# Hybrid gated sequence mixer followed by a sixteen-expert mixture-of-experts layer

A Trainium2 kernel in Tile, and a series of changes to it. Each change is traced through the code, then its result is given.

The kernel modulates and normalises a context and a token block, projects them by split high and low matmuls, runs an S5 scan and further mixers, merges their gated branches, and then applies a sixteen-expert layer. Most weights stream by `nc.sync.dma_start` through `ring` (four slots) and, in the expert part, also through `ring2` (twelve slots); `eload` picks the pool from `nload[0] % 16`. The expert loop takes eight pairs of experts: `gather` builds one-hot matrices and gathered inputs, `up_part` and `down_part` run the two weight stages, and `scatter_half` adds the result to `acc`. Tokens beyond `CAP` = 64 per expert go through `extra(1)` to `extra(3)` inside `tc.If` blocks, whose gathers use the single tiles held in `keep`. Semaphores are generated from tile accesses, and `manual_schedule` keeps the code's order on the four listed engines.

## The inputs

The reference program's inputs, by name, type and shape:

~~~text
x: float32 [1, 256, 1024]
c: float32 [1, 1024]
ctx: float32 [1, 256, 1024]
c_ctx: float32 [1024]
w_mod: float32 [1, 1024, 6144]
b_mod: float32 [1, 6144]
norm_mix_g: float32 [1, 1024]
norm_ffn_g: float32 [1, 1024]
w_in: float32 [1, 1024, 6176]
s5_lam_re: float32 [1, 2, 16, 64]
s5_lam_im: float32 [1, 2, 16, 64]
s5_log_step: float32 [1, 2, 16]
s5_b_re: float32 [1, 16, 64, 16]
s5_b_im: float32 [1, 16, 64, 16]
s5_c_re: float32 [1, 16, 16, 64]
s5_c_im: float32 [1, 16, 16, 64]
s5_d: float32 [1, 256]
s5_glu_w: float32 [1, 256, 256]
s5_glu_b: float32 [1, 256]
gla_gate_up: float32 [1, 2, 16, 256]
gla_gate_b: float32 [1, 2, 256]
gla_norm_g: float32 [1, 128]
hgrn_lower: float32 [1, 256]
hgrn_norm_g: float32 [1, 64]
w_branch_s5: float32 [1, 256, 1024]
w_branch_gla: float32 [1, 512, 1024]
w_branch_hgrn: float32 [1, 256, 1024]
w_out: float32 [1, 1024, 1024]
router_w: float32 [1024, 16]
router_b: float32 [16]
moe_w_up: float32 [1, 16, 1024, 1024]
moe_w_down: float32 [1, 16, 512, 1024]
final_norm_g: float32 [1024]
~~~

## The kernel

This version passes the check below. Parts that the changes do not touch are left out, as marked.

~~~python
import math
from contextlib import ExitStack
import concourse.bass as bass
import concourse.tile as tile
from concourse import mybir
from concourse._compat import with_exitstack
F32 = mybir.dt.float32
F32R = mybir.dt.float32r
BF16 = mybir.dt.bfloat16
I32 = mybir.dt.int32
U32 = mybir.dt.uint32
U8 = mybir.dt.uint8
AF = mybir.ActivationFunctionType
OP = mybir.AluOpType
AX = mybir.AxisListType
PSUM = bass.MemoryType.PSUM
D = 1024
KD = D // 128
NT = 256
NX = 256
EPS = 1e-6
TINY = 1e-20
NEG = 1e30
HP = 4000
NE = 16
CAP = 64
LV = (1, 2, 4, 8, 16, 32, 64)
# ... lines 28 to 30 left out
def tile_hybrid(ctx: ExitStack, tc: tile.TileContext, I, out, dbg=None):
    nc = tc.nc
    V, G, S, P = nc.vector, nc.gpsimd, nc.scalar, nc.tensor
    dbg = dbg or {}
    def pool(name, bufs=1, **kw):
        return tc.tile_pool(name=name, bufs=bufs, reuse_waits="tile", **kw)
    const = ctx.enter_context(pool("const"))
    psum = ctx.enter_context(pool("psum", bufs=8, space=PSUM))
    ring = ctx.enter_context(pool("ring", bufs=4))
    def bank(shape=(128, 512), dt=F32, tag="ps"):
        return psum.tile(list(shape), dt, name="ps", tag=tag, bufs=3 if tag == "pj" else 5)
    def dump(name, ap):
        if name in dbg:
            nc.sync.dma_start(dbg[name], ap)
    def tt(out, a, b, op, eng=None):
        (eng or V).tensor_tensor(out=out, in0=a, in1=b, op=op)
    ident = const.tile([128, 128], F32)
# ... lines 48 to 50 left out
    idx = const.tile([128, 128], I32)
    G.iota(idx, pattern=[[1, 128]], base=0, channel_multiplier=0)
    idp = const.tile([128, 128], I32)
    G.iota(idp, pattern=[[0, 128]], base=0, channel_multiplier=1)
    xr = const.tile([128, 128], I32)
    tt(xr, idx, idp, OP.bitwise_xor)
    masks = const.tile([128, len(LV), 128], U8)
    ge = const.tile([128, 128], F32)
# ... lines 59 to 61 left out
    zeros = const.tile([128, 256], F32)
    G.memset(zeros, 0.0)
    mhalf = const.tile([128, 8], F32)
    G.memset(mhalf, -0.5)
    headsel = const.tile([128, 2], F32)
    G.memset(headsel, 0.0)
    G.memset(headsel[0:64, 0:1], 1.0)
    G.memset(headsel[64:128, 1:2], 1.0)
    s5x, early, setup = ExitStack(), ExitStack(), ExitStack()
    s5p = s5x.enter_context(pool("s5", side="right"))
    ep = early.enter_context(pool("early", side="right"))
    tp_ = setup.enter_context(pool("setup", side="right"))
    rows = ep.tile([128, 128], F32)
    r0 = 0
    off = {}
    def add_rows(name, n):
        nonlocal r0
        ap = I[name]
        src = bass.AP(tensor=ap.tensor, offset=ap.offset, ap=[[128, n], [1, 128]])
        nc.scalar.dma_start(rows[r0:r0 + n, :], src)
        off[name] = r0
        r0 += n
# ... lines 84 to 87 left out
    ls = ep.tile([16, 2], F32)
# ... lines 89 to 91 left out
    vt = const.tile([128, 128], F32)
    V.tensor_copy(vt[:, 0:r0], vt_ps[:, 0:r0])
    def col(name, n=None):
        o = off[name]
        return vt[:, o:o + (n or 1)]
    xin = {}
    for part, nm in ((0, "ctx"), (1, "x")):
        for i in range(2):
            t = ep.tile([128, D], F32, name="xin", tag="xin", bufs=4)
            nc.sync.dma_start(t, I[nm][0, 128 * i:128 * i + 128, :])
            xin[part, i] = t
    def wload(src, shape):
        t = ring.tile([128, 2048], F32, name="w", tag="w")
        v = t
        if len(shape) == 2:
            v = t[:].rearrange("p (a b) -> p a b", a=shape[0])
        nc.sync.dma_start(v, src)
        return v
    w_mod = I["w_mod"][0]
    def load_wmod(g):
        return [wload(w_mod[128 * k:128 * k + 128, 2048 * g:2048 * g + 2048], (2048,)) for k in range(KD)]
    w_in = I["w_in"][0].rearrange("(k p) f -> p k f", p=128)
    def load_win(c0):
        return wload(w_in[:, :, c0:c0 + 256], (KD, 256))
    hp0 = ExitStack()
    hp0.enter_context(tc.high_priority(offset=HP))
    sgc = ep.tile([128, 16], F32)
    S.activation(sgc, vt[:, 0:16], AF.Sigmoid)
    sc = const.tile([128, KD, 32], F32)
# ... lines 121 to 123 left out
    mT = const.tile([128, 48, 2], F32)
    mrow = {}
    def modulation(g, wts, pool_, tag="mr"):
        ps = bank()
        for k in range(KD):
            for jj in range(4):
                P.matmul(ps[32 * jj:32 * jj + 32, :], sc[:, k, :], wts[k][:, 512 * jj:512 * jj + 512],
                         start=(k == 0), stop=(k == KD - 1))
        mr = pool_.tile([128, 512], F32, name="mr", tag=tag)
        S.activation(mr, ps, AF.Copy)
        mrow[g] = mr
        tp = bank()
        for i in range(4):
            P.transpose(tp[:, 128 * i:128 * i + 128], mr[:, 128 * i:128 * i + 128], ident)
        tt(mT[:, 16 * g:16 * g + 16, :].rearrange("p (j i) r -> p j i r", i=4),
           tp[:].rearrange("p (i j r) -> p j i r", i=4, j=4)[:, :, :, 0:2],
           vt[:, off["b_mod"] + 16 * g:off["b_mod"] + 16 * g + 16].rearrange("p (j i) -> p j i", i=4)
           [:, :, :, None].to_broadcast([128, 4, 4, 2]), OP.add)
    wm0 = load_wmod(0)
    hp0.close()
    lb = const.tile([128, 4], F32)
    hl = col("hgrn_lower", 2)
    hd = ep.tile([128, 2], F32)
    tt(hd, hl, hl, OP.subtract)
    he = ep.tile([128, 2], F32)
    S.activation(he, hd, AF.Exp)
    hr = ep.tile([128, 2], F32)
    V.reciprocal(hr, he)
    hp = ep.tile([128, 2], F32)
    tt(hp, he, hr, OP.mult)
    tt(lb[:, 0:2], hp, hp, OP.subtract)
    V.tensor_scalar(lb[:, 2:4], lb[:, 0:2], -1.0, 1.0, op0=OP.mult, op1=OP.add)
    dtr = tp_.tile([16, 128], F32)
# ... lines 157 to 159 left out
    sm = s5p.tile([128, 56, 16], F32)
    n_sm = [0]
    def small():
        n_sm[0] += 1
        return sm[:, n_sm[0] - 1, :]
    dt, al, th, mag = small(), small(), small(), small()
    lre, lim = col("s5_lam_re", 16), col("s5_lam_im", 16)
    V.tensor_copy(dt, dt_ps[:, 0:16])
    tt(al, lre, dt, OP.mult)
    tt(th, lim, dt, OP.mult)
    S.activation(mag, al, AF.Exp)
    MAGIC = 12582912.0
    C1, C2, C3 = 6.28125, 1.9350051879882812e-3, 3.0199160501e-7
    PI_C = 3.1415925
    def trig(dst, shift_turn, shift):
        kk, rr = small(), small()
        V.tensor_scalar(kk, th, 1.0 / (2 * math.pi), shift_turn, op0=OP.mult, op1=OP.add)
        V.tensor_scalar(kk, kk, MAGIC, None, op0=OP.add)
        V.tensor_scalar(kk, kk, -MAGIC, None, op0=OP.add)
        V.scalar_tensor_tensor(rr, kk, -C1, th, op0=OP.mult, op1=OP.add)
        V.scalar_tensor_tensor(rr, kk, -C2, rr, op0=OP.mult, op1=OP.add)
        V.scalar_tensor_tensor(rr, kk, -C3, rr, op0=OP.mult, op1=OP.add)
        if shift:
            V.tensor_scalar(rr, rr, shift, None, op0=OP.add)
        V.tensor_scalar(rr, rr, PI_C, -PI_C, op0=OP.min, op1=OP.max)
        S.activation(dst, rr, AF.Sin)
# ... lines 186 to 192 left out
    def cmul(or_, oi, xr_, xi, yr, yi, a, b, e1=None, e2=None):
        e1, e2 = e1 or V, e2 or V
        tt(a, xr_, yr, OP.mult, e1)
        tt(b, xi, yi, OP.mult, e1)
        tt(or_, a, b, OP.subtract, e1)
        tt(a, xr_, yi, OP.mult, e2)
        tt(b, xi, yr, OP.mult, e2)
        tt(oi, a, b, OP.add, e2)
# ... lines 201 to 219 left out
    tt(t2, nr, lim, OP.mult)
    tt(t1, t1, t2, OP.subtract)
    tt(fi, t1, den, OP.mult)
    b_nat = tp_.tile([128, 2, 8, 16], F32)
    c_ps = bank()
    for ri, (bn, cn) in enumerate((("s5_b_re", "s5_c_re"), ("s5_b_im", "s5_c_im"))):
        nc.scalar.dma_start(b_nat[:, ri], I[bn][0].rearrange("(a g) p h -> (g p) a h", g=2))
        c_nat = tp_.tile([16, 8, 128], F32, name="c_nat", tag="c_nat")
# ... lines 228 to 231 left out
    C = s5p.tile([128, 2, 8, 16], F32)
# ... lines 233 to 235 left out
    def dp(t):
        return t.rearrange("p (d a) -> p d a", d=2)[:, :, :, None].to_broadcast([128, 2, 8, 16])
    def bd(t):
        return t[:, None, :, :].to_broadcast([128, 2, 8, 16])
    w1 = tp_.tile([128, 2, 8, 16], F32)
    w2 = tp_.tile([128, 2, 8, 16], F32)
    w3 = tp_.tile([128, 2, 8, 16], F32)
    w4 = tp_.tile([128, 2, 8, 16], F32)
    bb = tp_.tile([128, 2, 2, 8, 16], F32)
    tt(w1, dp(fr), bd(b_nat[:, 0]), OP.mult)
    tt(w2, dp(fi), bd(b_nat[:, 1]), OP.mult)
    tt(bb[:, 0], w1, w2, OP.subtract)
    tt(w3, dp(fr), bd(b_nat[:, 1]), OP.mult, G)
    tt(w4, dp(fi), bd(b_nat[:, 0]), OP.mult, G)
    tt(bb[:, 1], w3, w4, OP.add, G)
    def big():
        return s5p.tile([128, 2, 8, 2, 128], F32, name="big", tag="big", bufs=3)
# ... lines 253 to 256 left out
    def jg(t, d, ri, j, g):
        return t[64 * g:64 * g + 64, d, :, ri, 32 * j + 16 * g:32 * j + 16 * g + 16]
    for n in range(4):
        if n == 0:
            for d in range(2):
                j = 3 if d == 0 else 0
                for g in range(2):
                    r = slice(64 * g, 64 * g + 64)
# ... lines 265 to 271 left out
        for d in range(2):
            j = 3 - n if d == 0 else n
            for g in range(2):
                r = slice(64 * g, 64 * g + 64)
                tt(jg(wsrc, d, 0, j, g), w1[r, d], w2[r, d], OP.subtract)
                tt(jg(wsrc, d, 1, j, g), w3[r, d], w4[r, d], OP.add, G)
    for n in range(1, 5):
# ... lines 279 to 282 left out
        for d in range(2):
            i = n - 1 if d == 0 else 4 - n
            for g in range(2):
                r = slice(64 * g, 64 * g + 64)
                tt(jg(vT, d, 0, i, g), w1[r, d], w2[r, d], OP.add)
                tt(jg(vT, d, 1, i, g), w3[r, d], w4[r, d], OP.subtract, G)
    cpad = tp_.tile([128, 8, 2, 32], F32)
    G.memset(cpad, 0.0)
# ... lines 291 to 293 left out
    R = s5p.tile([128, 2, 16, 64], F32)
# ... lines 295 to 303 left out
    ra = tp_.tile([128, 16, 32], F32)
    rb_ = tp_.tile([128, 16, 32], F32)
# ... lines 306 to 318 left out
    cf = s5p.tile([128, 2, 8, 64], F32)
# ... lines 320 to 323 left out
    for d in range(2):
        for a0 in range(0, 8, 2):
            ps = bank()
            for a in range(2):
                for ri in range(2):
                    o = (a * 2 + ri) * 128
                    P.transpose(ps[:, o:o + 128], wsrc[:, d, a0 + a, ri, :], ident)
            S.activation(wT[:, d, a0:a0 + 2].rearrange("p a r q -> p (a r q)"), ps, AF.Copy)
    e_ps = bank()
    for d in range(2):
# ... lines 334 to 338 left out
    tT = s5p.tile([128, 8, 4, 32], F32)
    d0 = tp_.tile([32, 8, 32], F32)
    S.activation(d0, ev[96:128, 0], AF.Copy)
    tt(d0, d0, ev[0:32, 1], OP.add)
    for j in range(4):
        rj = slice(32 * j, 32 * j + 32)
        V.tensor_copy(tT[rj, :, j, :], d0)
        for i in range(4):
            if i > j:
                S.activation(tT[rj, :, i, :], ev[32 * (3 - (i - j)):32 * (3 - (i - j)) + 32, 0], AF.Copy)
            elif i < j:
                S.activation(tT[rj, :, i, :], ev[32 * (j - i):32 * (j - i) + 32, 1], AF.Copy)
    hp = ExitStack()
    hp.enter_context(tc.high_priority(offset=HP))
    modulation(0, wm0, ep)
    gm = col("norm_mix_g", 8)
    Amix = const.tile([128, 2, 8], F32)
    for r in range(2):
        V.scalar_tensor_tensor(Amix[:, r], mT[:, 8:16, r], 1.0, gm, op0=OP.add, op1=OP.mult)
    def rstd_of(src, n, m, pool_, scr):
        ss = pool_.tile([128, m], F32, name="ss", tag="ss", bufs=2)
        for i in range(m):
            S.activation(scr, src(i), AF.Square, accum_out=ss[:, i:i + 1])
        t = pool_.tile([128, m], F32, name="sst", tag="sst", bufs=2)
        V.tensor_scalar(t, ss, 1.0 / n, EPS, op0=OP.mult, op1=OP.add)
        r = pool_.tile([128, m], F32, name="rs", tag="rs", bufs=2)
        tt(r, t, mhalf[:, 0:m], OP.pow, G)
        return r
    mid = ExitStack()
    up = mid.enter_context(pool("u"))
    uh = up.tile([128, KD, 512], F32R)
    ul = up.tile([128, KD, 512], F32R)
    for part in range(2):
        scr = ep.tile([128, D], F32, name="scr", tag="scr")
        rs = rstd_of(lambda i: xin[part, i], D, 2, const, scr)
        for i in range(2):
# ... lines 375 to 377 left out
            for q in range(2):
# ... lines 379 to 381 left out
                ut = ep.tile([128, 4, 128], F32, name="ut", tag="ut", bufs=2)
                r = 1 - part
                for k in range(4):
                    kk = q * 4 + k
                    V.tensor_scalar(ut[:, k, :], ps[:, 128 * k:128 * k + 128], Amix[:, r, kk:kk + 1],
                                    mT[:, kk, r:r + 1], op0=OP.mult, op1=OP.add)
                hs = uh[:, q * 4:q * 4 + 4, t0:t0 + 128]
                S.activation(hs, ut, AF.Copy)
                tt(ul[:, q * 4:q * 4 + 4, t0:t0 + 128], ut, hs.bitcast(F32), OP.subtract, G)
    hp.close()
    setup.close()
    early.close()
    spp = mid.enter_context(pool("split"))
    def split(src, shape):
        with tc.high_priority(offset=HP):
            h = spp.tile(list(shape), F32R, name="wh", tag="wh", bufs=2)
            S.activation(h, src, AF.Copy)
            l = spp.tile(list(shape), F32R, name="wl", tag="wl", bufs=2)
            tt(l, src, h[:].bitcast(F32), OP.subtract)
        return h, l
    def proj(wt, j, t0=0, t1=512):
        h, l = split(wt[:, :, 128 * j:128 * j + 128], (128, KD, 128))
        ps = bank(tag="pj")
        o = ps[:, 0:t1 - t0]
        for k in range(KD):
            P.matmul(o, h[:, k, :], uh[:, k, t0:t1], start=(k == 0), stop=False)
            P.matmul(o, h[:, k, :], ul[:, k, t0:t1], start=False, stop=False)
            P.matmul(o, l[:, k, :], uh[:, k, t0:t1], start=False, stop=(k == KD - 1))
        return o
    inp = mid.enter_context(pool("inp"))
    us = s5p.tile([128, 2, 512], F32)
    U = s5p.tile([128, 8, 128], F32)
    w = load_win(C_S5)
    for ct in range(2):
        ps = proj(w, ct)
        S.activation(us[:, ct, :], ps, AF.Copy)
        for j in range(4):
            for pl in range(4):
                (V if pl % 2 else G).tensor_copy(U[32 * j:32 * j + 32, ct * 4 + pl, :],
                                                 us[32 * pl:32 * pl + 32, ct, j::4])
    yh, yl = {}, {}
    def put_y(k, j, y, t):
        yh[k], yl[k] = t[:, j, 0, :], t[:, j, 1, :]
        S.activation(yh[k], y, AF.Copy)
        tt(yl[k], y, yh[k].bitcast(F32), OP.subtract)
    Y = big()
    Yv = Y[:].rearrange("p d a r q -> p (d a r q)").rearrange("p (d r t a c) -> p d r t a c", d=2, r=2, t=2, a=8)
    tmp = [s5p.tile([128, 4, 2, 64], F32, name=f"rt{i}") for i in range(4)]
    for d in range(2):
        for ph in range(2):
# ... lines 432 to 446 left out
            yi = Yv[:, d, 1, :, ph * 4:ph * 4 + 4, :].rearrange("p t a c -> p a t c")
            tt(yr, tmp[0], tmp[1], OP.add if d == 0 else OP.subtract, G)
            tt(yi, tmp[2], tmp[3], OP.subtract if d == 0 else OP.add, G)
    Xb = big()
    X = Xb[:].rearrange("p d a r q -> p (d a r q)")[:, 0:2080].rearrange("p (d r a c) -> p d r a c", d=2, r=2, a=8)
    def rev(ap, n):
        return bass.AP(tensor=ap.tensor, offset=ap.offset + n - 1, ap=[list(ap.ap[0]), [-1, n]])
    def run_scan(d, ri, t):
        y = Yv[:, d, ri, t].rearrange("p a c -> p (a c)")
        c_ = cf[:, d].rearrange("p a c -> p (a c)")
        if d == 0:
            V.tensor_tensor_scan(y, c_, y, 0.0, OP.mult, OP.add)
        else:
            V.tensor_tensor_scan(rev(y, 512), rev(c_, 512), rev(y, 512), 0.0, OP.mult, OP.add)
    i1 = s5p.tile([128, 8], F32)
    i2 = s5p.tile([128, 8], F32)
    yi0 = s5p.tile([128, 2, 8], F32)
    for d in range(2):
# ... lines 465 to 467 left out
        if d == 0:
            fr_, fi_ = Yv[:, 0, 0, 0, :, 63], Yv[:, 0, 1, 0, :, 63]
            cmul(X[:, 0, 0, :, 0], X[:, 0, 1, :, 0], fr_, fi_, R[:, 0, dsl, 63], R[:, 1, dsl, 63], i1, i2)
            cmul(yi0[:, 0], yi0[:, 1], X[:, 0, 0, :, 0], X[:, 0, 1, :, 0], e4r[:, dsl], e4i[:, dsl], i1, i2)
        else:
            fr_, fi_ = Yv[:, 1, 0, 0, :, 0], Yv[:, 1, 1, 0, :, 0]
            V.tensor_copy(X[:, 1, 0, :, 64], fr_)
            V.tensor_copy(X[:, 1, 1, :, 64], fi_)
            cmul(yi0[:, 0], yi0[:, 1], fr_, fi_, e64r[:, dsl], e64i[:, dsl], i1, i2)
        e = 0 if d == 0 else 63
        for ri in range(2):
            tt(i1, yi0[:, ri], mag4[:, dsl], OP.mult)
# ... lines 480 to 482 left out
        rs_ = R[:, 1, dsl, :]
        o = 1 if d == 0 else 0
        f = [t[:].rearrange("p a t c -> p (a t) c") for t in tmp]
        tt(f[0], Yv[:, d, 0, 1], rc, OP.mult)
# ... lines 487 to 489 left out
        if d == 0:
            tt(X[:, d, 0, :, o:o + 64], f[0], f[1], OP.subtract)
            tt(X[:, d, 1, :, o:o + 64], f[2], f[3], OP.add, G)
        else:
            tt(X[:, d, 0, :, o:o + 64], f[0], f[1], OP.add)
            tt(X[:, d, 1, :, o:o + 64], f[3], f[2], OP.subtract, G)
    y_ps = bank()
    for a in range(8):
        o = y_ps[:, 64 * a:64 * a + 64]
        P.matmul(o, tT[:, a].rearrange("p i q -> p (i q)"), U[:, a, 64:128], start=True, stop=False)
        for d in range(2):
            for ri in range(2):
                P.matmul(o, vT[:, d, a, ri, :], X[:, d, ri, a, d:d + 64], start=False, stop=(d == 1 and ri == 1))
    ys = s5p.tile([128, 2, 256], F32, name="ys", tag="rt0")
    ypv = y_ps[:].rearrange("p (t a c) -> p t a c", t=2, a=4)
    for i in range(4):
        for pl in range(4):
            S.activation(ys[32 * pl:32 * pl + 32, :, i::4], ypv[32 * i:32 * i + 32, :, pl, :], AF.Copy)
    for ct in range(2):
        V.scalar_tensor_tensor(ys[:, ct, :], us[:, ct, 256:512], vt[:, off["s5_d"] + ct:off["s5_d"] + ct + 1],
                               ys[:, ct, :], op0=OP.mult, op1=OP.add)
    sq = s5p.tile([128, 2, 256], F32, name="sq", tag="rt1")
    S.activation(sq, ys, AF.Square)
    V.tensor_scalar(sq, sq, 0.044715, 1.0, op0=OP.mult, op1=OP.add)
    tt(sq, sq, ys, OP.mult)
    S.activation(sq, sq, AF.Sigmoid, scale=2.0 * math.sqrt(2.0 / math.pi))
    tt(ys, ys, sq, OP.mult)
    glw = s5p.tile([128, 2, 256], F32)
    nc.sync.dma_start(glw, I["s5_glu_w"][0].rearrange("(k p) f -> p k f", p=128))
    ysp = inp.tile([128, 2, 2, 256], F32R)
    for a in range(2):
# ... lines 521 to 523 left out
        S.activation(sq[:, a, :], ps[:, 0:256], AF.Sigmoid,
                     bias=vt[:, off["s5_glu_b"] + a:off["s5_glu_b"] + a + 1])
        tt(sq[:, a, :], ys[:, a, :], sq[:, a, :], OP.mult)
        put_y(a, a, sq[:, a, :], ysp)
    dump("y_s5", sq)
    kg = inp.tile([128, 2, 512], F32)
# ... lines 530 to 532 left out
    wcode = ring.tile([128, 2048], F32, name="w", tag="w")[:, 0:256].rearrange("p (k f) -> p k f", k=KD)
# ... lines 534 to 540 left out
    codeT = inp.tile([128, 512], F32)
    V.tensor_copy(codeT, ps)
    gup = inp.tile([128, 512], F32)
# ... lines 544 to 548 left out
    vg = inp.tile([128, 4, 512], F32, name="vg", tag="vg")
    for half in range(2):
        w = load_win(C_V + 256 * half)
        for a in range(2):
            vT_ = inp.tile([128, 512], F32, name="ihT", tag="ihT")
# ... lines 554 to 559 left out
    qg = inp.tile([128, 2, 256], F32)
# ... lines 561 to 563 left out
    qh = inp.tile([128, 2, 256], F32)
    w = load_win(C_QH)
    for a in range(2):
        ps = proj(w, a, 256)
        sg = inp.tile([128, 256], F32, name="sg", tag="sg", bufs=2)
# ... lines 569 to 572 left out
    vh = inp.tile([128, 4, 256], F32, name="vh", tag="vh")
    for a in range(2):
        ihT = inp.tile([128, 512], F32, name="ihT", tag="ihT")
# ... lines 576 to 585 left out
    xs = late.tile([128, 2, D], F32)
# ... lines 587 to 589 left out
    mg = sp.tile([128, 8, 256], F32)
    fg = sp.tile([128, 2, 2, 512], F32, name="fg", tag="fA")
    for d in range(2):
        for a in range(2):
# ... lines 594 to 596 left out
            zz = sp.tile([128, 512], F32, name="zz", tag="mxkc")
            V.tensor_scalar(zz, z, bcol, 0.0, op0=OP.add, op1=OP.min)
            ab = sp.tile([128, 512], F32, name="ab", tag="mxpp")
# ... lines 600 to 604 left out
    def mixer(nm, q, kk, ff, vv, dv, c_out, c_norm, y0, perm):
        nh = 4
        def T(shape, name, **kw):
            return sp.tile(list(shape), F32, name=nm + name, tag="mx" + name, **kw)
# ... lines 609 to 635 left out
        AT = T((128, 2, 4, 256), "at")
# ... lines 637 to 701 left out
        on = sp.tile([128, 2, 4 * dv], F32, name=nm + "on", tag="mxkt")
# ... lines 703 to 716 left out
        ysp_ = inp.tile([128, nf, 2, 256], F32R, name=nm + "ysp", tag="v" + nm)
        for b in range(nf // 2):
            w = load_win(c_out + 256 * b)
            for a in range(2):
                ft = 2 * b + a
                pj = proj(w, a, 256)
                sg = sp.tile([128, 256], F32, name="sgo", tag="sgo")
                S.activation(sg, pj, AF.Sigmoid)
                gs = sp.tile([128, 256], F32, name="gso", tag="gso")
# ... lines 726 to 729 left out
                yt = sp.tile([128, 256], F32, name="yt", tag="sgo")
# ... lines 731 to 741 left out
    fh = sp.tile([128, 2, 2, 512], F32)
    kh = sp.tile([128, 2, 2, 512], F32)
# ... lines 744 to 755 left out
    ngl = inp.tile([128, 2], F32)
# ... lines 757 to 762 left out
    def gates(b, dst):
        for dq in range(4):
            w = load_win(C_G + 1024 * b + 256 * dq)
            for a in range(2):
                dst(2 * dq + a, proj(w, a, 256))
    def branch(nm, k0, kn):
# ... lines 769 to 773 left out
        for dt_ in range(8):
            h = spp.tile([128, kn, 128], F32R, name="wh", tag="wh", bufs=2)
            l = spp.tile([128, kn, 128], F32R, name="wl", tag="wl", bufs=2)
# ... lines 777 to 788 left out
    def gate_to(t):
        def f(i, ps):
            S.activation(t[:, i, :], ps, AF.Sigmoid)
        return f
# ... lines 793 to 796 left out
    def merge_b(i, ps):
        g_ = sp.tile([128, 256], F32, name="gt", tag="gt", bufs=2)
        S.activation(g_, ps, AF.Sigmoid)
        dt_, o = next(br_g)
        tt(g_, g_, o, OP.mult)
        tt(mg[:, dt_, :], mg[:, dt_, :], g_, OP.add, G)
    gates(1, merge_b)
    gate2 = sp.tile([128, 8, 256], F32, name="gate2", tag="fA")
    gates(2, gate_to(gate2))
    m_h = sp.tile([128, 8, 256], F32R, name="m_h", tag="mxat")
    m_l = sp.tile([128, 8, 256], F32R, name="m_l", tag="kh")
# ... lines 808 to 812 left out
    bc = late.tile([128, 4, 128], F32)
# ... lines 814 to 816 left out
    def bcast_row(src, pool_, name, tag=None):
        t = pool_.tile([128, D], F32, name=name, tag=tag or name)
        nc.scalar.dma_start(t, bass.AP(tensor=src.tensor, offset=src.offset, ap=[[0, 128], [1, D]]))
        return t
    m2 = bcast_row(I["b_mod"][0, 2 * D:3 * D], sp, "m2", "fh")
    rbb = const.tile([128, NE], F32)
    nc.scalar.dma_start(rbb, bass.AP(tensor=I["router_b"].tensor, offset=I["router_b"].offset, ap=[[0, 128], [1, NE]]))
    rw = const.tile([128, KD, NE], F32)
    nc.scalar.dma_start(rw, I["router_w"].rearrange("(k p) e -> p k e", p=128))
    def add_rows_b(g, dst, j0):
        for hf in range(2):
            ps = bank()
            P.matmul(ps, bc[:, j0 + hf, :], mrow[g], start=True, stop=True)
            tt(dst[:, 512 * hf:512 * hf + 512], dst[:, 512 * hf:512 * hf + 512], ps, OP.add)
# ... lines 831 to 833 left out
    Aff = const.tile([128, 8], F32)
# ... lines 835 to 837 left out
    for hf in range(2):
        for kq in range(2):
            w = wload(w_out[512 * kq:512 * kq + 512, 512 * hf:512 * hf + 512].rearrange("(k p) f -> p k f", p=128), (4, 512))
            for k2 in range(2):
                oh_, ol_ = split(w[:, 2 * k2:2 * k2 + 2, :], (128, 2, 512))
                for k in range(2):
                    kk = 4 * kq + 2 * k2 + k
                    for i in range(2):
# ... lines 846 to 849 left out
                        P.matmul(acc_o[i], m_h[:, kk, ts], ol_[:, k, :], start=False, stop=False)
                        P.matmul(acc_o[i], m_l[:, kk, ts], oh_[:, k, :], start=False, stop=(kk == 7))
        fs = slice(512 * hf, 512 * hf + 512)
        for i in range(2):
            mt = sp.tile([128, 512], F32, name="mt", tag="mxkc")
            tt(mt, acc_o[i], m2[:, fs], OP.mult)
            tt(xs[:, i, fs], xs[:, i, fs], mt, OP.add)
    dump("h", xs)
    sx.close()
    mid.close()
    moe = ctx.enter_context(pool("moe"))
    ring2 = ctx.enter_context(pool("ring2", bufs=12, side="right"))
    zh = moe.tile([128, 2, D], F32R, name="zh", tag="zh")
    zl = moe.tile([128, 2, D], F32R, name="zl", tag="zl")
    vTt = moe.tile([128, KD, 256], F32, name="vTt", tag="tmp8")
    scr = moe.tile([128, D], F32, name="scr2", tag="xxg", bufs=2)
    rs = rstd_of(lambda i: xs[:, i, :], D, 2, const, scr)
    for i in range(2):
        zt = moe.tile([128, D], F32, name="zt", tag="xxg", bufs=2)
        V.tensor_scalar(zt, xs[:, i, :], rs[:, i:i + 1], None, op0=OP.mult)
        for q in range(2):
# ... lines 871 to 873 left out
            for k in range(4):
                kk = q * 4 + k
                V.tensor_scalar(vTt[:, kk, 128 * i:128 * i + 128], ps[:, 128 * k:128 * k + 128], Aff[:, kk:kk + 1],
                                mT[:, 24 + kk, 0:1], op0=OP.mult, op1=OP.add)
        S.activation(zh[:, i, :], zt, AF.Copy)
        tt(zl[:, i, :], zt, zh[:, i, :].bitcast(F32), OP.subtract, G)
    lps = bank((128, 2, NE))
    for i in range(2):
        for k in range(KD):
            P.matmul(lps[:, i, :], vTt[:, k, 128 * i:128 * i + 128], rw[:, k, :], start=(k == 0), stop=(k == KD - 1))
    rt = moe
    def rtile(shape, name, dt=F32):
        return rt.tile(list(shape), dt, name=name)
# ... lines 887 to 889 left out
    V.tensor_reduce(out=mx, in_=lg, op=OP.max, axis=AX.X)
    tt(lg, lg, mx[:, :, None].to_broadcast([128, 2, NE]), OP.subtract)
    S.activation(lg, lg, AF.Exp)
    V.tensor_reduce(out=mx, in_=lg, op=OP.add, axis=AX.X)
# ... lines 894 to 965 left out
    acc = moe.tile([128, 2, D], F32, name="acc", tag="tmp8")
    G.memset(acc, 0.0)
    nload = [0]
    def eload(src, shape):
        p_, n_ = (ring, 4) if nload[0] % 16 >= 12 else (ring2, 12)
        nload[0] += 1
        t = p_.tile([128, 2048], F32, name="w", tag="w")
        v = t[:].rearrange("p (a b) -> p a b", a=shape[0])
        nc.sync.dma_start(v, src)
        return v
    keep = {}
    def T(shape, name, dt=F32, bufs=2, o=""):
        if o and name in ("pj", "oh", "xg", "ohT", "gsl"):
            if name not in keep:
                keep[name] = moe.tile(list(shape), dt, name="o" + name)
            return keep[name]
        return moe.tile(list(shape), dt, name=name, tag="x" + name, bufs=bufs)
    def gather(pr_, j):
        o = "o" if j else ""
        e0 = 2 * pr_
        pm = posm[:, :, e0:e0 + 2]
        if j:
            pj = T((128, 2, 2), "pj", o=o)
            V.tensor_scalar(pj, pm, float(-CAP * j), None, op0=OP.add)
            pm = pj[:]
        oh = T((128, 2, 128), "oh", F32R, o=o)
        for i in range(2):
            tt(oh[:, i, :].rearrange("p (e s) -> p e s", e=2), iof[:, None, :].to_broadcast([128, 2, CAP]),
               pm[:, i, :, None].to_broadcast([128, 2, CAP]), OP.is_equal)
        xg = T((128, KD, 128), "xg", F32, 2, o=o)
        for q in range(2):
            ps = bank()
            for k in range(4):
                kk = 4 * q + k
                n = 0
                for i in range(2):
                    for z in (zh, zl):
                        P.matmul(ps[:, 128 * k:128 * k + 128], z[:, i, 128 * kk:128 * kk + 128], oh[:, i, :],
                                 start=(n == 0), stop=(n == 3))
                        n += 1
            for k in range(4):
                kk = 4 * q + k
                if k % 2:
                    S.activation(xg[:, kk, :], ps[:, 128 * k:128 * k + 128], AF.Identity, scale=Aff[:, kk:kk + 1],
                                 bias=mT[:, 24 + kk, 0:1])
                else:
                    V.tensor_scalar(xg[:, kk, :], ps[:, 128 * k:128 * k + 128], Aff[:, kk:kk + 1],
                                    mT[:, 24 + kk, 0:1], op0=OP.mult, op1=OP.add)
        tp = bank()
        for i in range(2):
            P.transpose(tp[:, 128 * i:128 * i + 128], oh[:, i, :].bitcast(F32), ident)
        for i in range(2):
            P.matmul(tp[:, 256:256 + NE], oh[:, i, :].bitcast(F32), gates[:, i, :], start=(i == 0), stop=(i == 1))
        ohT = T((128, 256), "ohT", F32R, o=o)
        S.activation(ohT, tp[:, 0:256], AF.Copy)
        gsl = T((128, 1), "gsl", F32, o=o)
        for e in range(2):
            V.tensor_copy(gsl[64 * e:64 * e + 64, :], tp[64 * e:64 * e + 64, 256 + e0 + e:257 + e0 + e])
        return xg, ohT, gsl
    def up_part(wu, xg, pg, pu, ks):
        for k in ks:
            for pp_, c0 in ((pg, 0), (pu, 512)):
                for e in range(2):
                    es = slice(64 * e, 64 * e + 64)
                    P.matmul(pp_[es, :], xg[:, k, es], wu[e][k // 2][:, k % 2, c0:c0 + 512],
                             start=(k == 0), stop=(k == KD - 1))
    def down_part(pg, pu, wd, gsl, between=None, o=""):
        hid = T((128, 512), "hid", F32, o=o)
        S.activation(hid, pg, AF.Silu)
        tt(hid, hid, pu, OP.mult)
        nxt = between() if between else None
        tp = bank()
        for k in range(4):
            P.transpose(tp[:, 128 * k:128 * k + 128], hid[:, 128 * k:128 * k + 128], ident)
        hT = T((128, 4, 128), "hT", F32, o=o)
        S.activation(hT[:, 0:2].rearrange("p k s -> p (k s)"), tp[:, 0:256], AF.Copy)
        V.tensor_copy(hT[:, 2:4].rearrange("p k s -> p (k s)"), tp[:, 256:512])
        ys_ = []
        for hf in range(2):
            py = bank()
            for k in range(4):
                for e in range(2):
                    es = slice(64 * e, 64 * e + 64)
                    P.matmul(py[es, :], hT[:, k, es], wd[e][k // 2][:, k % 2, 512 * hf:512 * hf + 512],
                             start=(k == 0), stop=(k == 3))
            y_h = T((128, 512), "y_h", F32R, o=o)
            S.activation(y_h, py, AF.Copy, scale=gsl)
            y_l = T((128, 512), "y_l", F32R, o=o)
            V.scalar_tensor_tensor(y_l, py, gsl, y_h[:].bitcast(F32), op0=OP.mult, op1=OP.subtract)
            ys_.append((y_h, y_l))
            if o:
                scatter_half(hf, y_h, y_l)
        return ys_, nxt
    cur_ohT = [None]
    def scatter_half(hf, y_h, y_l):
        fs = slice(512 * hf, 512 * hf + 512)
        for i in range(2):
            po = bank()
            P.matmul(po, cur_ohT[0][:, 128 * i:128 * i + 128], y_h, start=True, stop=False)
            P.matmul(po, cur_ohT[0][:, 128 * i:128 * i + 128], y_l, start=False, stop=True)
            tt(acc[:, i, fs], acc[:, i, fs], po, OP.add)
    def units(nm, n, pr_):
        ws = [[None] * n, [None] * n]
        for b in range(n):
            for e in range(2):
                src = I[nm][0, 2 * pr_ + e].rearrange("(k p) f -> p k f", p=128)
                ws[e][b] = eload(src[:, 2 * b:2 * b + 2, :], (2, 1024))
        return ws
    def load_pair(pr_):
        return units("moe_w_up", 4, pr_), units("moe_w_down", 2, pr_)
    ET = mybir.EngineType
    ctx.enter_context(tc.manual_schedule(engines={ET.PE, ET.Activation, ET.DVE, ET.Pool}))
    T((128, 2, 2), "pj", o="o")
    T((128, 2, 128), "oh", F32R, o="o")
    T((128, KD, 128), "xg", o="o")
    T((128, 256), "ohT", F32R, o="o")
    T((128, 1), "gsl", o="o")
    W = load_pair(0)
    g_cur = gather(0, 0)
    pend = None
    for pr_ in range(8):
        wu, wd = W
        rv = nc.values_load(cnt[0:1, pr_:pr_ + 1], min_val=0, max_val=256)
        def extra(j):
            xg, ohT, gsl = gather(pr_, j)
            cur_ohT[0] = ohT
            pg, pu = bank(), bank()
            up_part(wu, xg, pg, pu, range(KD))
            down_part(pg, pu, wd, gsl, o="o")
        xg, ohT, gsl = g_cur
        pg, pu = bank(tag="pj"), bank(tag="pj")
        up_part(wu, xg, pg, pu, range(2))
        if pend:
            ys_, cur_ohT[0] = pend
            for hf in range(2):
                scatter_half(hf, *ys_[hf])
        g_save = (xg, ohT, gsl, pg, pu)
        with tc.If(rv > CAP):
            extra(1)
        with tc.If(rv > 2 * CAP):
            extra(2)
            extra(3)
        xg, ohT, gsl, pg, pu = g_save
        up_part(wu, xg, pg, pu, range(2, KD))
        if pr_ < 7:
            W = load_pair(pr_ + 1)
        ys_, g_cur = down_part(pg, pu, wd, gsl, (lambda: gather(pr_ + 1, 0)) if pr_ < 7 else None)
        pend = (ys_, ohT)
    ys_, cur_ohT[0] = pend
    for hf in range(2):
        scatter_half(hf, *ys_[hf])
    dump("moe", acc)
    m5 = bcast_row(I["b_mod"][0, 5 * D:6 * D], moe, "m5", "zh")
    fgn = bcast_row(I["final_norm_g"], moe, "fgn", "zl")
    add_rows_b(2, m5, 2)
    scr = moe.tile([128, D], F32, name="scr3", tag="xxg", bufs=2)
# ... lines 1122 to 1127 left out
_INS = ['x', 'c', 'ctx', 'c_ctx', 'w_mod', 'b_mod', 'norm_mix_g', 'norm_ffn_g', 'w_in',
# ... lines 1129 to 1132 left out
def kernel(**inputs):
# ... lines 1134 to 1138 left out
    for name in _INS:
        a = _np.ascontiguousarray(inputs[name])
        arrays[f"in_{name}"] = a
        args[name] = nc.dram_tensor(f"in_{name}", a.shape, mybir.dt.from_np(a.dtype), kind="ExternalInput").ap()
    out = nc.dram_tensor("out_0", (1, NT, D), F32, kind="ExternalOutput").ap()
    with tile.TileContext(nc) as tc:
        tile_hybrid(tc, args, out)
    r = _run(nc, [arrays], core_ids=[0])
    return r.results[0]["out_0"]
~~~

## The check

Each version is built for the chip and then run in the instruction-level simulator with its race detector on. The run must end, and the outputs must be finite and agree with the reference within bounds. A version can fail by a data race (a PSUM bank conflict among them), a semaphore race, a deadlock, NaN or inf, wrong values, a read of memory that it has not written, or a refusal by the build. The simulator fills memory that was never written with NaN and refuses most reads of bytes that still belong to an earlier tile. Tile gives a tile its slot at its first write; tiles of one tag take their slots in the order in which the code first writes them, while other ready work may be reordered; a deadlock over slots is found when the kernel is built.

## Change 1, to the kernel above

~~~diff
--- before.py
+++ after.py
@@ -985,10 +985,10 @@
         e0 = 2 * pr_
         pm = posm[:, :, e0:e0 + 2]
         if j:
-            pj = T((128, 2, 2), "pj", o=o)
+            pj = T((128, 2, 2), "pj")
             V.tensor_scalar(pj, pm, float(-CAP * j), None, op0=OP.add)
             pm = pj[:]
-        oh = T((128, 2, 128), "oh", F32R, o=o)
+        oh = T((128, 2, 128), "oh", F32R, 2)
         for i in range(2):
             tt(oh[:, i, :].rearrange("p (e s) -> p e s", e=2), iof[:, None, :].to_broadcast([128, 2, CAP]),
                pm[:, i, :, None].to_broadcast([128, 2, CAP]), OP.is_equal)
~~~

The change lets gather's pj and oh for the overflow passes (j > 0) rotate through the tags "xpj" and "xoh" with two buffers, instead of using the kept tiles. Two things are to be checked: whether each oh slot is free of its earlier tile's readers when a gather inside tc.If writes it, and whether the kept pj and oh tiles, still created before W = load_pair(0), may stay unwritten.

`V` writes each `oh` with two `tt(..., OP.is_equal)` steps. Its readers all stand in `gather`: 32 matmuls of `zh` and `zl`, two transposes and two `gates` matmuls. `gather(0, 0)` precedes the loop and `gather(pr_ + 1, 0)` sits inside the previous `down_part`, so in the code order kept on TensorE every reader of the base `oh` precedes the `tc.If` lines. `g_save` carries `xg, ohT, gsl, pg, pu` and no `oh`. The first block writes one `oh` and the second two; "xoh" has two slots, and no earlier tile still needs either. "xpj" is written only for `j > 0`, and the same two `tt` steps are its only readers.

The early calls for "pj" and "oh" with `o="o"` put tiles named "opj" and "ooh" into `keep`. `gather` now leaves `o` empty for both, so it never reaches them. A slot is given at the first write, so they take none, and no instruction reads them. `xg`, `ohT` and `gsl` still come from `keep` for `j > 0`, so no block competes with `g_save`.

Verdict: it passes the check.

Result: the version passed the check.

## Change 2, to the kernel above

~~~diff
--- before.py
+++ after.py
@@ -973,12 +973,7 @@
         v = t[:].rearrange("p (a b) -> p a b", a=shape[0])
         nc.sync.dma_start(v, src)
         return v
-    keep = {}
     def T(shape, name, dt=F32, bufs=2, o=""):
-        if o and name in ("pj", "oh", "xg", "ohT", "gsl"):
-            if name not in keep:
-                keep[name] = moe.tile(list(shape), dt, name="o" + name)
-            return keep[name]
         return moe.tile(list(shape), dt, name=name, tag="x" + name, bufs=bufs)
     def gather(pr_, j):
         o = "o" if j else ""
@@ -992,7 +987,7 @@
         for i in range(2):
             tt(oh[:, i, :].rearrange("p (e s) -> p e s", e=2), iof[:, None, :].to_broadcast([128, 2, CAP]),
                pm[:, i, :, None].to_broadcast([128, 2, CAP]), OP.is_equal)
-        xg = T((128, KD, 128), "xg", F32, 2, o=o)
+        xg = T((128, KD, 128), "xg", F32, o=o)
         for q in range(2):
             ps = bank()
             for k in range(4):
@@ -1073,25 +1068,23 @@
         return ws
     def load_pair(pr_):
         return units("moe_w_up", 4, pr_), units("moe_w_down", 2, pr_)
-    ET = mybir.EngineType
-    ctx.enter_context(tc.manual_schedule(engines={ET.PE, ET.Activation, ET.DVE, ET.Pool}))
-    T((128, 2, 2), "pj", o="o")
-    T((128, 2, 128), "oh", F32R, o="o")
-    T((128, KD, 128), "xg", o="o")
-    T((128, 256), "ohT", F32R, o="o")
-    T((128, 1), "gsl", o="o")
+    ctx.enter_context(tc.manual_schedule())
     W = load_pair(0)
     g_cur = gather(0, 0)
     pend = None
     for pr_ in range(8):
         wu, wd = W
         rv = nc.values_load(cnt[0:1, pr_:pr_ + 1], min_val=0, max_val=256)
-        def extra(j):
-            xg, ohT, gsl = gather(pr_, j)
-            cur_ohT[0] = ohT
-            pg, pu = bank(), bank()
-            up_part(wu, xg, pg, pu, range(KD))
-            down_part(pg, pu, wd, gsl, o="o")
+        def more(j):
+            if j * CAP >= NT:
+                return
+            with tc.If(rv > j * CAP):
+                xg, ohT, gsl = gather(pr_, j)
+                cur_ohT[0] = ohT
+                pg, pu = bank(), bank()
+                up_part(wu, xg, pg, pu, range(KD))
+                down_part(pg, pu, wd, gsl, o="o")
+                more(j + 1)
         xg, ohT, gsl = g_cur
         pg, pu = bank(tag="pj"), bank(tag="pj")
         up_part(wu, xg, pg, pu, range(2))
@@ -1100,11 +1093,7 @@
             for hf in range(2):
                 scatter_half(hf, *ys_[hf])
         g_save = (xg, ohT, gsl, pg, pu)
-        with tc.If(rv > CAP):
-            extra(1)
-        with tc.If(rv > 2 * CAP):
-            extra(2)
-            extra(3)
+        more(1)
         xg, ohT, gsl, pg, pu = g_save
         up_part(wu, xg, pg, pu, range(2, KD))
         if pr_ < 7:
~~~

The change drops the keep tiles so that every gather rotates through two-buffer tags, nests the overflow passes in more(j), and calls tc.manual_schedule() without an engine list. Two things are to be checked: whether two slots per tag suffice while g_save's xg, ohT and gsl stay live across the nested tc.If blocks, and whether eload's DMAs find ring and ring2 slots under the new schedule.

`gather(0, 0)` writes its `xg` into one of the two "xxg" slots. Its readers are `up_part(wu, xg, pg, pu, range(2))` before `more(1)` and `up_part(wu, xg, pg, pu, range(2, KD))` after it. `more(1)` opens a `tc.If` whose body contains `more(2)` and `more(3)`; recursion ends at 4 * 64 = 256 = `NT`. The outer body thus writes three `xg` tiles, which use both slots. A `tc.If` body is scheduled as one unit, so it starts only with both free, and one is. The missing slot is released by the second `up_part`, which code order puts behind the block. The block waits for those matmuls and they wait for the block.

`ohT` and `gsl` are short in the same way, since `g_save` holds one of two slots of each, but `gather` writes `xg` before them, so `xg` is met first.

The loads are not the obstacle. Pair 0's 8 + 4 loads fit the twelve `ring2` slots, and `load_pair(pr_ + 1)` stands after `more(1)`, so it is never reached. The build deadlocks at the first pair.

Verdict: it deadlocks.

Result: the version deadlocked.

~~~text
DeadlockException: Deadlock detected!
Tile xg_4217 (needed by I-4211, BassTileConditionalBlock from kernel.py::1081) is waiting for a slot of tag 'xxg' of pool 'moe' (bufs=2); only 1 of that tag's slots is held (by xg_4134), but this control-flow block can't start until as many are free as its body uses.
If the tiles on a line above must be live at the same time, raise bufs= for their tag or give some of them another tag.
  line 1133, in kernel: with tile.TileContext(nc) as tc:
~~~

## Change 3, to the kernel above

~~~diff
--- before.py
+++ after.py
@@ -140,7 +140,6 @@
            vt[:, off["b_mod"] + 16 * g:off["b_mod"] + 16 * g + 16].rearrange("p (j i) -> p j i", i=4)
            [:, :, :, None].to_broadcast([128, 4, 4, 2]), OP.add)
     wm0 = load_wmod(0)
-    hp0.close()
     lb = const.tile([128, 4], F32)
     hl = col("hgrn_lower", 2)
     hd = ep.tile([128, 2], F32)
@@ -348,8 +347,6 @@
                 S.activation(tT[rj, :, i, :], ev[32 * (3 - (i - j)):32 * (3 - (i - j)) + 32, 0], AF.Copy)
             elif i < j:
                 S.activation(tT[rj, :, i, :], ev[32 * (j - i):32 * (j - i) + 32, 1], AF.Copy)
-    hp = ExitStack()
-    hp.enter_context(tc.high_priority(offset=HP))
     modulation(0, wm0, ep)
     gm = col("norm_mix_g", 8)
     Amix = const.tile([128, 2, 8], F32)
@@ -388,7 +385,6 @@
                 hs = uh[:, q * 4:q * 4 + 4, t0:t0 + 128]
                 S.activation(hs, ut, AF.Copy)
                 tt(ul[:, q * 4:q * 4 + 4, t0:t0 + 128], ut, hs.bitcast(F32), OP.subtract, G)
-    hp.close()
     setup.close()
     early.close()
     spp = mid.enter_context(pool("split"))
~~~

The change removes both hp0.close() and the later hp stack, so the tc.high_priority entered through hp0 is never explicitly closed. Two things are to be checked: whether modulation(0, wm0, ep) still drains wm0's eight loads through ring's four slots with no priority over the setup work, and whether a high_priority left open is sound for everything built after it, including split and manual_schedule.

`load_wmod(0)` makes eight tiles of tag "w" in `ring`, which has four slots. `modulation` loops `k` outermost, and four matmuls read each `wts[k]`. Tiles 0 to 3 take the slots; once the `k = 0` matmuls finish, tile 4 follows, and so on to tile 7. These matmuls also need a "ps" bank, which tag order, independent of priority, places behind the setup banks. Setup banks such as the one for `wT` are filled by transposes of `wsrc` and emptied by `S.activation`, with no `ring` operand. So modulation waits for setup, setup does not wait for modulation, and `load_win(C_S5)` queues behind all eight tiles.

`hp0` received only `tc.high_priority(offset=HP)`; the pools belong to other stacks, and `setup.close()` and `early.close()` remain. Left open, the offset covers every later instruction alike and gives none an advantage over another; `split` still nests its own. Priority only chooses among ready instructions, while generated semaphores and slot waits enforce dependencies. In the expert loop, `manual_schedule` fixes the four engines' order whatever the priority.

Verdict: it passes the check.

Result: the version passed the check.

## Change 4, to the kernel above

~~~diff
--- before.py
+++ after.py
@@ -992,7 +992,7 @@
         for i in range(2):
             tt(oh[:, i, :].rearrange("p (e s) -> p e s", e=2), iof[:, None, :].to_broadcast([128, 2, CAP]),
                pm[:, i, :, None].to_broadcast([128, 2, CAP]), OP.is_equal)
-        xg = T((128, KD, 128), "xg", F32, 2, o=o)
+        xg = T((128, KD, 128), "xg", F32, 2)
         for q in range(2):
             ps = bank()
             for k in range(4):
@@ -1005,12 +1005,8 @@
                         n += 1
             for k in range(4):
                 kk = 4 * q + k
-                if k % 2:
-                    S.activation(xg[:, kk, :], ps[:, 128 * k:128 * k + 128], AF.Identity, scale=Aff[:, kk:kk + 1],
-                                 bias=mT[:, 24 + kk, 0:1])
-                else:
-                    V.tensor_scalar(xg[:, kk, :], ps[:, 128 * k:128 * k + 128], Aff[:, kk:kk + 1],
-                                    mT[:, 24 + kk, 0:1], op0=OP.mult, op1=OP.add)
+                V.tensor_scalar(xg[:, kk, :], ps[:, 128 * k:128 * k + 128], Aff[:, kk:kk + 1], mT[:, 24 + kk, 0:1],
+                                op0=OP.mult, op1=OP.add)
         tp = bank()
         for i in range(2):
             P.transpose(tp[:, 128 * i:128 * i + 128], oh[:, i, :].bitcast(F32), ident)
~~~

The change lets the overflow gathers take xg from the rotating two-buffer tag "xxg", and evacuates all eight xg blocks with V.tensor_scalar. Two things are to be checked: whether V.tensor_scalar gives odd kk the same scaled and shifted values as S.activation did, and whether "xxg" has a free slot for each extra(j) while g_save's xg awaits up_part(wu, xg, pg, pu, range(2, KD)).

`S.activation` with `AF.Identity` forms `scale * in + bias`, as the Trainium skill's page "ScalarE: Activation LUTs" states. `V.tensor_scalar` with `op0=OP.mult, op1=OP.add` multiplies by the same `Aff[:, kk:kk + 1]` and adds the same `mT[:, 24 + kk, 0:1]`. Odd `kk` keep their values up to fp32 rounding, so this place holds.

Tag "xxg" has two slots. `gather(0, 0)` fills one, and `g_save` keeps it until `up_part(wu, xg, pg, pu, range(2, KD))`. The first `tc.If` writes one `xg` into the other slot and returns it. The second holds `extra(2)` and `extra(3)`, two `xg` tiles. Its body is scheduled as one unit, so it starts only with both slots free, and one is. The other is released by an `up_part` that `manual_schedule` keeps behind this block on TensorE: each waits for the other.

Loads stall behind the circle. Pair 1 fills `ring`'s four slots, then needs `ring2`, whose twelve pair-0 tiles are still to be read by the block and the steps after it. Pair 2's `ring` loads wait on those four. The build deadlocks.

Verdict: it deadlocks.

Result: the version deadlocked.

~~~text
DeadlockException: Deadlock detected!
Tile w_5279 (needed by I-5280, InstDMACopy from kernel.py::974) is waiting for a slot of tag 'w' (without tag= or offset=, a tile's tag is its name) of pool 'ring' (bufs=4); all of that tag's slots are held by w_4665, w_4667, w_4669, w_4671.
Tile w_4673 (needed by I-4674, InstDMACopy from kernel.py::974) is waiting for a slot of tag 'w' (without tag= or offset=, a tile's tag is its name) of pool 'ring2' (bufs=12); all of that tag's slots are held by w_4112, w_4114, w_4116, w_4118, w_4120, w_4122, w_4124, w_4126, w_4128, w_4130, w_4132, w_4134.
[cut]
~~~

## Change 5, to the kernel above

~~~diff
--- before.py
+++ after.py
@@ -992,7 +992,7 @@
         for i in range(2):
             tt(oh[:, i, :].rearrange("p (e s) -> p e s", e=2), iof[:, None, :].to_broadcast([128, 2, CAP]),
                pm[:, i, :, None].to_broadcast([128, 2, CAP]), OP.is_equal)
-        xg = T((128, KD, 128), "xg", F32, 2, o=o)
+        xg = T((128, KD, 128), "xg", F32, o=o)
         for q in range(2):
             ps = bank()
             for k in range(4):
@@ -1073,25 +1073,23 @@
         return ws
     def load_pair(pr_):
         return units("moe_w_up", 4, pr_), units("moe_w_down", 2, pr_)
-    ET = mybir.EngineType
-    ctx.enter_context(tc.manual_schedule(engines={ET.PE, ET.Activation, ET.DVE, ET.Pool}))
-    T((128, 2, 2), "pj", o="o")
-    T((128, 2, 128), "oh", F32R, o="o")
-    T((128, KD, 128), "xg", o="o")
-    T((128, 256), "ohT", F32R, o="o")
-    T((128, 1), "gsl", o="o")
+    ctx.enter_context(tc.manual_schedule())
     W = load_pair(0)
     g_cur = gather(0, 0)
     pend = None
     for pr_ in range(8):
         wu, wd = W
         rv = nc.values_load(cnt[0:1, pr_:pr_ + 1], min_val=0, max_val=256)
-        def extra(j):
-            xg, ohT, gsl = gather(pr_, j)
-            cur_ohT[0] = ohT
-            pg, pu = bank(), bank()
-            up_part(wu, xg, pg, pu, range(KD))
-            down_part(pg, pu, wd, gsl, o="o")
+        def more(j):
+            if j * CAP >= NT:
+                return
+            with tc.If(rv > j * CAP):
+                xg, ohT, gsl = gather(pr_, j)
+                cur_ohT[0] = ohT
+                pg, pu = bank(), bank()
+                up_part(wu, xg, pg, pu, range(KD))
+                down_part(pg, pu, wd, gsl, o="o")
+                more(j + 1)
         xg, ohT, gsl = g_cur
         pg, pu = bank(tag="pj"), bank(tag="pj")
         up_part(wu, xg, pg, pu, range(2))
@@ -1100,11 +1098,7 @@
             for hf in range(2):
                 scatter_half(hf, *ys_[hf])
         g_save = (xg, ohT, gsl, pg, pu)
-        with tc.If(rv > CAP):
-            extra(1)
-        with tc.If(rv > 2 * CAP):
-            extra(2)
-            extra(3)
+        more(1)
         xg, ohT, gsl, pg, pu = g_save
         up_part(wu, xg, pg, pu, range(2, KD))
         if pr_ < 7:
~~~

The change nests the overflow passes in more(j), calls tc.manual_schedule() without an engine list, and leaves the keep tiles to be created by the first overflow gather. Two things are to be checked: whether keep tiles created inside a tc.If remain valid for gathers in later branches and pairs, and whether eload's DMAs get ring and ring2 slots when no engine list is given.

`keep` is filled while the code is traced: `more(1)` of pair 0 creates the five tiles, and every later overflow gather gets the same ones. A slot is given at the first write, which stands inside that block wherever the tile is created. Each overflow gather rewrites `pj`, both halves of `oh`, all eight `xg` blocks, `ohT` and both 64-row halves of `gsl` before reading them, so an untaken branch leaves nothing that another needs. The kept `xg` is named "oxg", so nested bodies take no "xxg", "xohT" or "xgsl" slot from `g_save`.

Each pair issues 8 up and 4 down loads. Of every sixteen loads the `% 16` rule sends twelve to `ring2` and four to `ring`, so load n reuses the slot of load n - 16. For pair p these are the four down tiles of pair p - 2 and the eight up tiles of pair p - 1. The last readers of both, `down_part` of pair p - 2 and `up_part(wu, xg, pg, pu, range(2, KD))` of pair p - 1, precede `load_pair` in the code. Full code order, DMAs included, therefore closes no circle.

Verdict: it passes the check.

Result: the version passed the check.

## Change 6, on top of change 5

~~~diff
--- before.py
+++ after.py
@@ -973,12 +973,7 @@
         v = t[:].rearrange("p (a b) -> p a b", a=shape[0])
         nc.sync.dma_start(v, src)
         return v
-    keep = {}
     def T(shape, name, dt=F32, bufs=2, o=""):
-        if o and name in ("pj", "oh", "xg", "ohT", "gsl"):
-            if name not in keep:
-                keep[name] = moe.tile(list(shape), dt, name="o" + name)
-            return keep[name]
         return moe.tile(list(shape), dt, name=name, tag="x" + name, bufs=bufs)
     def gather(pr_, j):
         o = "o" if j else ""
@@ -1073,7 +1068,13 @@
         return ws
     def load_pair(pr_):
         return units("moe_w_up", 4, pr_), units("moe_w_down", 2, pr_)
-    ctx.enter_context(tc.manual_schedule())
+    ET = mybir.EngineType
+    ctx.enter_context(tc.manual_schedule(engines={ET.PE, ET.Activation, ET.DVE, ET.Pool}))
+    T((128, 2, 2), "pj", o="o")
+    T((128, 2, 128), "oh", F32R, o="o")
+    T((128, KD, 128), "xg", o="o")
+    T((128, 256), "ohT", F32R, o="o")
+    T((128, 1), "gsl", o="o")
     W = load_pair(0)
     g_cur = gather(0, 0)
     pend = None
~~~

The change removes keep so that all gathers rotate through two-buffer tags, restores the four-engine manual_schedule, and adds five T(..., o="o") calls whose results are unused. Two things are to be checked: whether those five never-written tiles take no slot from their tags, and whether two slots per tag serve the nested more(j) gathers while g_save's xg, ohT and gsl remain live.

The five added `T(..., o="o")` calls create tiles tagged "xpj", "xoh", "xxg", "xohT" and "xgsl". Their results are discarded and never written, and a slot is given at the first write, so they occupy none.

In the version it starts from, overflow gathers had `keep`; now their `xg` rotates through the two "xxg" slots. `gather(0, 0)` fills one, held until `up_part(wu, xg, pg, pu, range(2, KD))`. The outer `tc.If` of `more(1)` contains `more(2)` and `more(3)`: three `xg` tiles, which use both slots. Scheduled as one unit, it needs both free and finds one. The releasing `up_part` stands behind it in TensorE's kept order, so each waits for the other. `ohT` and `gsl` lack slots likewise, but `gather` writes `xg` first.

The sync engine is not in the list, so loads run ahead and stall too. Pair 1 fills `ring`'s four slots (`nload` 12 to 15); load 16 needs `ring2`, whose twelve pair-0 tiles still await readers in the block or after it. Pair 2's `ring` loads wait on those four. The build deadlocks.

Verdict: it deadlocks.

Result: the version deadlocked.

~~~text
DeadlockException: Deadlock detected!
Tile w_5305 (needed by I-5306, InstDMACopy from kernel.py::974) is waiting for a slot of tag 'w' (without tag= or offset=, a tile's tag is its name) of pool 'ring' (bufs=4); all of that tag's slots are held by w_4678, w_4680, w_4682, w_4684.
Tile w_4686 (needed by I-4687, InstDMACopy from kernel.py::974) is waiting for a slot of tag 'w' (without tag= or offset=, a tile's tag is its name) of pool 'ring2' (bufs=12); all of that tag's slots are held by w_4112, w_4114, w_4116, w_4118, w_4120, w_4122, w_4124, w_4126, w_4128, w_4130, w_4132, w_4134.
[cut]
~~~
